# A change to a kernel

A Trainium2 kernel in Tile. Each change is traced through the code before it is run; then its result is given, and at the end why.

## The inputs

From the reference program:

~~~python
D_MODEL = 1024
BATCH = 1
SEQ = 512
DEPTH = 2
MEM_LEN = 256
EPS = 1e-6
NEG_INF = -1e30
FORCE_SCORE = 1e4
CONV_CH = 512
CONV_WIDTH = 31
NSA_HEADS = 8
NSA_KV_GROUPS = 2
NSA_HEAD_DIM = 64
CMP_BLOCK = 32
CMP_STRIDE = 16
CMP_HIDDEN = 256
SLC_BLOCK = 64
N_SELECT = 16
WINDOW = 512
NSA_QBLOCK = 64
MLA_HEADS = 4
Q_RANK = 384
KV_RANK = 256
QK_NOPE = 128
QK_ROPE = 64
V_DIM = 128
ROPE_THETA = 10000.0
ATTN_QBLOCK = 128
REL_BUCKETS = 32
REL_MAX_DIST = 128
XATTN_HEADS = 4
XATTN_HEAD_DIM = 128
FFN_HIDDEN = -(-8 * D_MODEL // (3 * 256)) * 256
IN_SIZES = (2 * CONV_CH, NSA_HEADS * NSA_HEAD_DIM, 6 * NSA_KV_GROUPS * NSA_HEAD_DIM, 3 * NSA_HEADS, Q_RANK, KV_RANK, QK_ROPE, 3 * D_MODEL)
IN_COLS = 2 * CONV_CH + NSA_HEADS * NSA_HEAD_DIM + 6 * NSA_KV_GROUPS * NSA_HEAD_DIM + 3 * NSA_HEADS + Q_RANK + KV_RANK + QK_ROPE + 3 * D_MODEL
kernel_name = 'hybrid_conformer_nsa_mla_block'
~~~

The reference program's inputs, by name, type and shape:

~~~text
x: float32 [1, 512, 1024]
mem: float32 [1, 256, 1024]
positions: int32 [1, 512]
rel_bias: float32 [32, 8]
norm_mix: float32 [2, 1024]
norm_xattn: float32 [2, 1024]
norm_mem: float32 [2, 1024]
norm_ffn: float32 [2, 1024]
norm_final: float32 [1024]
w_in: float32 [2, 1024, 6104]
conv_w: float32 [2, 31, 512]
conv_b: float32 [2, 512]
conv_ln_g: float32 [2, 512]
conv_ln_b: float32 [2, 512]
w_branch_conv: float32 [2, 512, 1024]
cmp_pos_k: float32 [2, 32, 64]
cmp_w1_k: float32 [2, 2048, 256]
cmp_b1_k: float32 [2, 256]
cmp_w2_k: float32 [2, 256, 64]
cmp_pos_v: float32 [2, 32, 64]
cmp_w1_v: float32 [2, 2048, 256]
cmp_b1_v: float32 [2, 256]
cmp_w2_v: float32 [2, 256, 64]
w_branch_nsa: float32 [2, 512, 1024]
mla_norm_q: float32 [2, 384]
mla_norm_kv: float32 [2, 256]
w_uq: float32 [2, 384, 768]
w_ukv: float32 [2, 256, 1024]
w_branch_mla: float32 [2, 512, 1024]
w_out: float32 [2, 1024, 1024]
w_xq: float32 [2, 1024, 512]
w_xkv: float32 [2, 1024, 1024]
w_xo: float32 [2, 512, 1024]
w_gate_up: float32 [2, 1024, 5632]
w_down: float32 [2, 2816, 1024]
~~~

## The kernel

This version passes the check below. Parts that the changes do not touch are left out, as marked.

~~~python
import math
from contextlib import ExitStack, nullcontext
from functools import partial
from itertools import chain, cycle, islice, product as pairs
import concourse.bass as bass
import concourse.tile as tile
from concourse import mybir
from concourse._compat import with_exitstack
F32 = mybir.dt.float32
F32R = mybir.dt.float32r
I32 = mybir.dt.int32
AF = mybir.ActivationFunctionType
OP = mybir.AluOpType
PSUM = bass.MemoryType.PSUM
DRAM = bass.MemoryType.DRAM
L = 2
T = 512
D = 1024
NT = T // 128
KD = D // 128
MEM = 256
EPS = 1e-6
NEG = -1e30
CH = 512
TAPS = 31
HEADS = 8
NCMP = 31
FFN = 2816
NBIAS = 640
Z_A, Z_B, Z_Q = 0, 512, 1024
Z_KC, Z_VC, Z_KS, Z_VS, Z_KW, Z_VW = 1536, 1664, 1792, 1920, 2048, 2176
Z_G, Z_CQ, Z_CKV, Z_KR = 2304, 2328, 2712, 2968
Z_M = 3032
def pieces(value, bits, n):
    out = []
    for _ in range(n - 1):
        e = math.frexp(value)[1]
        step = 2.0 ** (e - bits)
        part = math.floor(value / step) * step
        out.append(part)
        value -= part
    return out + [value]
@with_exitstack
def kernel_body(ctx, tc, x, mem, positions, rel_bias, norm_mix, norm_xattn, norm_mem, norm_ffn, norm_final,
# ... lines 45 to 50 left out
    low = ctx.enter_context(tc.tile_pool(name="low", bufs=1))
    cst = ctx.enter_context(tc.tile_pool(name="cst", bufs=1))
    sb = ctx.enter_context(tc.tile_pool(name="sb", bufs=1))
    odd = ctx.enter_context(tc.tile_pool(name="odd", bufs=1))
    ps = ctx.enter_context(tc.tile_pool(name="ps", bufs=1, space=PSUM))
    dr = ctx.enter_context(tc.tile_pool(name="dr", bufs=1, space=DRAM))
    BUFS = {"op": 36, "P": 6, "PTh": 2, "PTl": 2, "raw": 2, "wh": 3, "wl": 3, "o8": 1, "u": 2, "ca": 4, "BT": 2,
            "st": 16, "st2": 8, "gB": 1, "vec": 1, "kc": 1, "vc": 1, "g24": 1, "rst": 1, "vT": 1, "gm": 2}
    PBUFS = {"mm": 3, "pv": 1, "s": 2, "t": 2}
    ODD = {"u", "st2", "vT", "g24", "rst"}
    def new(tag, shape=(128, 512), dt=F32, name=None):
        return (odd if tag in ODD else sb).tile(list(shape), dt, name=name or tag, tag=tag, bufs=BUFS[tag])
    def bank(tag, name=None):
        return ps.tile([128, 512], F32, name=name or f"ps_{tag}", tag=tag, bufs=PBUFS[tag])
    def f(ap):
        return ap.bitcast(F32)
    end = object()
    def mm3(o, lh, ll, rh, rl, start, stop):
        nc.tensor.matmul(o, lh, rh, start=start, stop=False)
        nc.tensor.matmul(o, lh, rl, start=False, stop=False)
        tick(nc.tensor.matmul(o, ll, rh, start=False, stop=stop))
    def hilo(hi, lo, src, scale=None):
        if scale is None:
            nc.scalar.copy(hi, src)
            nc.vector.tensor_tensor(lo, src, f(hi), op=OP.subtract)
        else:
            nc.scalar.activation(hi, src, AF.Copy, scale=scale)
            nc.vector.scalar_tensor_tensor(lo, src, scale, f(hi), op0=OP.mult, op1=OP.subtract)
    def load(parts):
        raw = new("raw", (128, 2048))
        for view, src in parts(raw):
            nc.sync.dma_start(view, src)
        return raw
    def unit(src, shape):
        n = math.prod(shape)
        h = new("wh", (128, 1024), F32R)
        l = new("wl", (128, 1024), F32R)
        names = " ".join("abc"[:len(shape)])
        kw = dict(zip("abc", shape))
        hv = h[:, :n].rearrange(f"p ({names}) -> p {names}", **kw) if len(shape) > 1 else h[:, :n]
        lv = l[:, :n].rearrange(f"p ({names}) -> p {names}", **kw) if len(shape) > 1 else l[:, :n]
        hilo(hv, lv, src)
        return hv, lv
    def fm_blocks(w, cols, kt):
        per = 2048 // (kt * 128)
        for i in range(0, len(cols), per):
            c = cols[i:i + per]
            n = len(c)
            def parts(raw):
                rv = raw[:, :kt * n * 128].rearrange("p (k c) -> p k c", k=kt)
                j = 0
                while j < n:
                    e = j + 1
                    while e < n and c[e] == c[e - 1] + 128:
                        e += 1
                    yield (rv[:, :, j * 128:e * 128],
                           w[:, c[j]:c[j] + (e - j) * 128].rearrange("(k p) c -> p k c", p=128))
                    j = e
            raw = load(parts)
            rv = raw[:, :kt * n * 128].rearrange("p (k c) -> p k c", k=kt)
            for j in range(n):
                yield unit(rv[:, :, j * 128:(j + 1) * 128], (kt, 128))
    def fm_steps(o, wu, xs, kt, cols=((0, 512),)):
        wh, wl = wu
        for c0, c1 in cols:
            for k in range(kt):
                yield
                xh, xl = xs(k)
                mm3(o[:, c0:c1], wh[:, k, :], wl[:, k, :], xh[:, c0:c1], xl[:, c0:c1], k == 0, k == kt - 1)
    def run(steps):
        for _ in steps:
            pass
    def fm_gemm(*args):
        run(fm_steps(*args))
    mhalf = low.tile([128, 8], F32, name="mhalf")
    nc.vector.memset(mhalf, -0.5)
    warm = low.tile([128, 8], F32, name="warm")
    seen = low.tile([128, 1], F32, name="seen")
# ... lines 129 to 131 left out
    pos_i = low.tile([128, NT], I32, name="pos_i")
    pos_f = low.tile([128, NT], F32, name="pos_f")
    freq = low.tile([128, 56], F32, name="freq")
    ident = cst.tile([128, 128], F32, name="ident")
    ones = cst.tile([128, 128], F32, name="ones")
# ... lines 137 to 140 left out
    xd = dr.tile([T, D], F32, name="xd")
    vd = dr.tile([HEADS, NBIAS], F32, name="vd")
    md = dr.tile([4, 128, 2 * MEM], F32, name="md")
    hTh = cst.tile([128, KD, T], F32R, name="hTh")
    hTl = cst.tile([128, KD, T], F32R, name="hTl")
    def hx(k):
        return hTh[:, k, :], hTl[:, k, :]
    def rows_bcast(src, n):
        return bass.AP(tensor=src.tensor, offset=src.offset, ap=[[0, 128], [1, n]])
    def load_gain(vec):
        g = new("gB", (128, D))
        nc.scalar.dma_start(g, rows_bcast(vec, D))
        return g
    def rstd_of(ss, n):
        r = new("st", (128, 8), name="rs")
        if n == 2:
            nc.vector.scalar_tensor_tensor(r[:, 0:1], ss[:, 0:1], EPS, ss[:, 1:2], op0=OP.add, op1=OP.add)
        else:
            nc.vector.tensor_scalar(r[:, 0:1], ss[:, 0:1], EPS, None, op0=OP.add)
        latest["power"] = nc.gpsimd.tensor_tensor(r[:, 1:2], r[:, 0:1], mhalf[:, 0:1], op=OP.pow)
        return r[:, 1:2]
    def rstd_refined(ss):
        r = new("st", (128, 8), name="rs")
        v, s, a, t, w = (r[:, i:i + 1] for i in range(5))
        nc.vector.scalar_tensor_tensor(v, ss[:, 0:1], EPS, ss[:, 1:2], op0=OP.add, op1=OP.add)
        nc.scalar.activation(s, v, AF.Sqrt)
        nc.vector.reciprocal(a, s)
        nc.vector.scalar_tensor_tensor(t, a, v, a, op0=OP.mult, op1=OP.mult)
        nc.vector.scalar_tensor_tensor(w, t, -3.0, a, op0=OP.add, op1=OP.mult)
        return w
    def square(ss, halves, hn, i):
        hn[i] = new("P", name="hn")
        nc.scalar.activation(hn[i], halves[i], AF.Square, scale=1.0 / 32.0, accum_out=ss[:, i:i + 1])
    def second_squared(halves):
        ss, hn = new("st", (128, 8), name="ss"), {}
        square(ss, halves, hn, 1)
        return ss, hn
    def norm_rows(halves, g, begun=None):
        ss, hn = begun or (new("st", (128, 8), name="ss"), {})
        for i in range(2):
# ... lines 181 to 187 left out
                latest["normed"] = nc.vector.scalar_tensor_tensor(hn[i], xh, r, g[:, i * 512:(i + 1) * 512],
                                                                  op0=OP.mult, op1=OP.mult)
        return [hn[i] for i in range(2)]
    def turn(src, n):
        tp = bank("t")
        for c in range(n):
            nc.tensor.transpose(tp[:, c * 128:(c + 1) * 128], src[:, c * 128:(c + 1) * 128], ident)
        return tp
    def norm_to_hT(halves, g, t, keep=None):
        for turned in norm_then_turn(halves, g, t, keep):
            turned(None)
    def norm_then_turn(halves, g, t, keep=None, begun=None):
        def turned(i, h, product):
            with tc.issue_after(product.ins) if product else nullcontext():
                tp = turn(h, 4).rearrange("p (k c) -> p k c", k=4)
            if keep is not None:
                for dst, k in keep[i]:
                    nc.scalar.copy(dst[:, :, t * 128:(t + 1) * 128], tp[:, k:k + dst.shape[1], :])
            hilo(hTh[:, 4 * i:4 * i + 4, t * 128:(t + 1) * 128], hTl[:, 4 * i:4 * i + 4, t * 128:(t + 1) * 128], tp)
        return [partial(turned, i, h) for i, h in enumerate(norm_rows(halves, g, begun))]
    def turn_next(turns):
        for turned in turns.pop(0) if turns else ():
            turned(latest["product"])
    def first_tokens(x, g, raws):
        keep = tc.keep_in_program_order
        factors, hn, banks, ws = {}, {}, {}, {}
        def factor(t):
            ss = new("st", (128, 8), name="ss")
            hn[t] = [new("P", name="hn") for _ in range(2)]
            for c in range(2):
                keep(nc.scalar.activation(hn[t][c], x(t)[c], AF.Square, scale=1.0 / 32.0, accum_out=ss[:, c:c + 1]))
            r = new("st", (128, 8), name="rs")
            keep(nc.vector.scalar_tensor_tensor(r[:, 0:1], ss[:, 0:1], EPS, ss[:, 1:2], op0=OP.add, op1=OP.add))
            nc.gpsimd.tensor_tensor(r[:, 1:2], r[:, 0:1], mhalf[:, 0:1], op=OP.pow)
            factors[t] = r[:, 1:2]
        def normed(t, c):
            keep(nc.vector.scalar_tensor_tensor(hn[t][c], x(t)[c], factors[t], g[:, c * 512:(c + 1) * 512],
                                                op0=OP.mult, op1=OP.mult))
        def kept_split(hi, lo, src):
            keep(nc.scalar.copy(hi, src))
            keep(nc.vector.tensor_tensor(lo, src, f(hi), op=OP.subtract))
        def turned(t, c):
            k, s = slice(4 * c, 4 * c + 4), slice(t * 128, (t + 1) * 128)
            kept_split(hTh[:, k, s], hTl[:, k, s], turn(hn[t][c], 4).rearrange("p (k c) -> p k c", k=4))
        def weights(i):
            h, lo = (new(w, (128, 1024), F32R)[:, 0:688].rearrange("p (k c) -> p k c", k=2) for w in ("wh", "wl"))
            kept_split(h, lo, raws[i // 2][:, i % 2 * 2:i % 2 * 2 + 2, :])
            return [(2 * i + j, h[:, j, :], lo[:, j, :]) for j in range(2)]
# ... lines 236 to 258 left out
    def show(name, ap, view=None):
        if dbg is not None and name in dbg:
            dst = dbg[name] if view is None else view(dbg[name])
            nc.sync.dma_start(dst, ap)
    cosT = cst.tile([128, NT, 32], F32, name="cosT")
    sinT = cst.tile([128, NT, 32], F32, name="sinT")
    nsinT = cst.tile([128, NT, 32], F32, name="nsinT")
# ... lines 266 to 290 left out
    def bias_rows():
        rb = new("st", (128, 8), name="rb")[0:33]
        nc.vector.memset(rb, NEG)
        nc.sync.dma_start(rb[0:32], rel_bias)
        for c0, c1 in ((0, 512), (512, NBIAS)):
            oh = new("ca", name="oh")
            nc.sync.dma_start(oh[0:33, 0:c1 - c0], c_onehot[:, c0:c1])
            v = bank("s")
            nc.tensor.matmul(v[0:HEADS, 0:c1 - c0], rb, oh[0:33, 0:c1 - c0], start=True, stop=True)
            s = new("ca", name="vs")
            nc.vector.tensor_copy(s[0:HEADS, 0:c1 - c0], v[0:HEADS, 0:c1 - c0])
            nc.scalar.dma_start(vd[:, c0:c1], s[0:HEADS, 0:c1 - c0])
    def back(ap, first, step, n):
        return bass.AP(tensor=ap.tensor, offset=ap.offset + first, ap=[list(x) for x in ap.ap[:-1]] + [[-step, n]])
    def tm_gemm(accs, units, ks, kt, ahead, turns):
        held = []
        def run(group, t):
            for k, wh, wl in group:
                xh, xl = ks(k)
                xh, xl = xh[:, t * 128:(t + 1) * 128], xl[:, t * 128:(t + 1) * 128]
                o = accs[t][:, 0:wh.shape[-1]]
                nc.tensor.matmul(o, xh, wh, start=k == 0, stop=False)
                nc.tensor.matmul(o, xh, wl, start=False, stop=False)
                latest["product"] = nc.tensor.matmul(o, xl, wh, start=False, stop=k == kt - 1)
# ... lines 315 to 326 left out
    def stack_q(dst, src, odd, scale):
        a, b = (slice(64, 128), slice(0, 64)) if odd else (slice(0, 64), slice(64, 128))
        nc.scalar.activation(dst[a], src[a], AF.Copy, scale=scale)
        nc.vector.scalar_tensor_tensor(dst[b], src[a], scale, f(dst[a]), op0=OP.mult, op1=OP.subtract)
    def stack_k(da, db, src, second):
        r = slice(64, 128) if second else slice(0, 64)
        o = slice(0, 64) if second else slice(64, 128)
        nc.scalar.copy(da[r], src[r])
        nc.scalar.copy(da[o], src[r])
        nc.vector.tensor_tensor(db[r], src[r], f(da[r]), op=OP.subtract)
        nc.scalar.copy(db[o], db[r])
    def summed(l):
        W, V = w_gate_up[l], w_down[l]
        n, rows = FFN - 256, 64
        up = {i: dr.tile([512, n], F32, name=f"up{l}_{i}") for i in (0, 2)}
        down = {i: dr.tile([128, FFN // 256, 512], F32, name=f"down{l}_{i}") for i in range(4)}
        def added(s, w):
            for dst, src in ((0, w[1][0]), (2, w[0][0]), (1, w[0][0]), (3, w[0][1])):
                if dst in s:
                    yield s[dst], src, None
            for dst, src in ((0, w[1][1]), (2, w[1][0]), (1, s[0]), (3, s.get(1))):
                if dst in s:
                    yield s[dst], src, OP.add
        def steps():
            for r, c in pairs(range(0, 512, rows), (0, n // 2)):
                yield from added({i: t[r:r + rows, c:c + n // 2] for i, t in up.items()},
                                 [[W[q + r:q + r + rows, o + 256 + c:o + 256 + c + n // 2] for q in (0, 512)]
                                  for o in (0, FFN)])
            for j in range(FFN // 256):
                yield from added({i: t[:, j, :] for i, t in down.items()},
                                 [[V[(2 * j + e) * 128:(2 * j + e + 1) * 128, o:o + 512] for e in range(2)]
                                  for o in (0, 512)])
        return up, down, steps()
    latest = {}
    paced = {"due": 0.0, "rate": 0.0, "issued": 0, "steps": iter(()), "halted": False}
    def tick(product):
        latest["product"] = product
        paced["due"] += paced["rate"]
        if paced["due"] >= 1.0 and not paced["halted"]:
            paced["due"] -= 1.0
            for dst, src, op in islice(paced["steps"], 1):
                paced["issued"] += 1
                d = nc.gpsimd.dma_start(dst, src, accum_op=op) if op else nc.gpsimd.dma_start(dst, src)
                tc.add_manual_dep(d.ins, product.ins.name, mybir.DependencyInfo(
                    mybir.DependencyClass.Sync, mybir.DependencyReason.DATA), reason="paced")
    def mix(l, x_src, g_mix, x_now, more_x, spill_x, turns):
        W = w_in[l]
        def tm_load(k0, n=4, between=lambda: None):
            def parts(raw):
                rv = raw[:, :4 * 344].rearrange("p (k c) -> p k c", k=4)
                for k in range(0, 4, n):
                    for j, c0, c1 in ((0, Z_VS, Z_KW), (128, Z_VW, Z_CQ), (280, Z_KR, Z_M)):
                        yield (rv[:, k:k + n, j:j + c1 - c0],
                               W[(k0 + k) * 128:(k0 + k + n) * 128, c0:c1].rearrange("(k p) c -> p k c", p=128))
                    if k == 0:
                        between()
            return load(parts)[:, :4 * 344].rearrange("p (k c) -> p k c", k=4)
# ... lines 384 to 408 left out
        def x_units():
            n = KD // len(tm_raw)
            for i, rv in enumerate(tm_raw):
                for k in range(0, n, 2):
                    if l == 0 and i * n + k < 6:
                        continue
                    h, lo = unit(rv[:, k:k + 2, :], (2, 344))
                    yield [(i * n + k + j, h[:, j, :], lo[:, j, :]) for j in range(2)]
# ... lines 417 to 434 left out
        V = [new("op", (128, 4, 128), F32R, name="V") for t in range(NT)]
        def rope(dst, src, n, t):
            s4 = src.rearrange("p h (q d) -> p h q d", q=2)
            d4 = dst.rearrange("p h (q d) -> p h q d", q=2)
            tmp = new("P", name="rt")
            nc.vector.tensor_tensor(tmp[:, 0:n * 64].rearrange("p (h d) -> p h d", d=32),
                                    src.rearrange("p h (q d) -> p (h q) d", q=2),
                                    cosT[:, t, None, :].to_broadcast([128, 2 * n, 32]), op=OP.mult)
            nc.vector.tensor_tensor(d4[:, :, 0, :], s4[:, :, 1, :],
                                    nsinT[:, t, None, :].to_broadcast([128, n, 32]), op=OP.mult)
            nc.vector.tensor_tensor(d4[:, :, 1, :], s4[:, :, 0, :],
                                    sinT[:, t, None, :].to_broadcast([128, n, 32]), op=OP.mult)
            nc.vector.tensor_tensor(dst, dst, tmp[:, 0:n * 64].rearrange("p (h d) -> p h d", h=n), op=OP.add)
# ... lines 448 to 488 left out
        for i, wu in enumerate(fm_blocks(W, [Z_CQ, Z_CQ + 128, Z_CQ + 256, Z_CKV, Z_CKV + 128], KD)):
# ... lines 490 to 500 left out
        X = {}
        K2 = {}
        Q2 = [None] * HEADS
        blocks = fm_blocks(W, [Z_KC, Z_KS, Z_KW, Z_VC] + [Z_Q + 128 * i for i in range(4)], KD)
        def projected(then, *args):
            p = bank("mm")
            yield from fm_steps(p, next(blocks), hx, KD)
            then(p, *args)
# ... lines 509 to 529 left out
        def stacked_keys(p, b):
            for g in range(2):
                K2[b, g] = (new("op", dt=F32R), new("op", dt=F32R))
                stack_k(*K2[b, g], p, g == 1)
        def stacked_queries(p, h):
            for o in range(2):
                Q2[h + o] = new("op", dt=F32R)
                stack_q(Q2[h + o], p, o == 1, 0.125)
# ... lines 538 to 568 left out
        def compress_out(i):
# ... lines 570 to 590 left out
            yield
            o = bank("mm")
            if i == 0:
                for k in range(2):
# ... lines 595 to 608 left out
        def pump(n):
            for _ in range(n):
                next(filler, None)
        def until(part):
            while part not in done:
                next(filler)
        def braid(main, other):
            while True:
                for _ in range(2):
                    if next(main, end) is end:
                        return
                    yield
                if next(other, end) is not end:
                    yield
        kn = [None] * 4
        Vm = [None] * NT
        rq = [load(lambda raw: [(raw[:, 0:1152].rearrange("p (k c) -> p k c", k=3),
                                 w_uq[l][:, c:c + 384].rearrange("(k p) c -> p k c", p=128))])
              [:, 0:1152].rearrange("p (k h c) -> p k h c", k=3, h=2) for c in (0, 384)]
# ... lines 628 to 632 left out
        def queries(h0):
            wn = unit(rq[h0 // 2][:, :, :, 0:128], (3, 2, 128))
            for h in range(h0, h0 + 2):
                p = bank(next(idle))
                c = h - h0
                for k in range(3):
                    mm3(p, wn[0][:, k, c, :], wn[1][:, k, c, :], cqT[k][0], cqT[k][1], k == 0, k == 2)
                qn[h] = (new("op", dt=F32R), new("op", dt=F32R))
                hilo(qn[h][0], qn[h][1], p)
# ... lines 642 to 660 left out
        def keys(h):
            p = bank(next(idle))
            for k in range(2):
                c = slice(k * 512 + h * 128, k * 512 + (h + 1) * 128)
                mm3(p, wk[0][0][:, c], wk[0][1][:, c], ckvT[k][0], ckvT[k][1], k == 0, k == 1)
            kn[h] = (new("op", dt=F32R), new("op", dt=F32R))
            kf = new("P", name="kf")
            nc.vector.tensor_tensor(kf, p, rk, op=OP.mult)
            hilo(kn[h][0], kn[h][1], kf)
        def values():
            for t in range(NT):
                p = bank(next(idle))
                s = slice(t * 128, (t + 1) * 128)
                for k in range(2):
                    c = slice(k * 512, (k + 1) * 512)
                    mm3(p, ckvT[k][0][:, s], ckvT[k][1][:, s], wk[1][0][:, c], wk[1][1][:, c], k == 0, k == 1)
                Vm[t] = (new("op", dt=F32R), new("op", dt=F32R))
                hilo(Vm[t][0], Vm[t][1], p, rst[:, 4 + t:5 + t])
# ... lines 679 to 683 left out
        def head_scores(h):
            P = [None] * NT
            for i in range(NT - 1, -1, -1):
                n = (i + 1) * 128
                q = slice(i * 128, (i + 1) * 128)
                S = bank("s")
# ... lines 690 to 732 left out
        def conv_stats(t):
            tp = bank("mm")
            for m in range(4):
                nc.tensor.transpose(tp[:, m * 128:(m + 1) * 128], us[m][:, t * 128:(t + 1) * 128], ident)
# ... lines 737 to 748 left out
        def conv_swish(m):
            tp = bank("mm")
            for t in range(NT):
                nc.tensor.transpose(tp[:, t * 128:(t + 1) * 128], cn[t][:, m * 128:(m + 1) * 128], ident)
            y = new("ca", name="cy")
            th = new("u", (128, T + TAPS - 1), name="cth")
            nc.scalar.activation(y, tp, AF.Identity, bias=lb[:, m:m + 1], scale=lg[:, m:m + 1])
            nc.scalar.activation(th[:, 0:T], tp, AF.Tanh, bias=hb[:, 4 + m:5 + m], scale=hb[:, m:m + 1])
            nc.vector.scalar_tensor_tensor(y, th[:, 0:T], 1.0, y, op0=OP.add, op1=OP.mult)
            cS.append((new("op", dt=F32R), new("op", dt=F32R)))
            hilo(cS[m][0], cS[m][1], y, 0.5)
        def split4(src):
            r = []
            for k in range(4):
                r.append((new("op", dt=F32R), new("op", dt=F32R)))
                hilo(r[k][0], r[k][1], src[k])
            return r
        acc = []
        fin = []
        def merge_steps(b, w, act):
            blocks = fm_blocks(W, [Z_M + b * D + 128 * m for m in range(KD)], KD)
            def gate():
                p = bank("mm")
                yield from fm_steps(p, next(blocks), hx, KD)
                gt = new("gm")
                nc.scalar.activation(gt, p, AF.Tanh, scale=0.5)
                ahead.append(gt)
            ahead = []
            yield from gate()
            for m in range(KD):
                if m + 1 < KD:
                    yield from gate()
                if m % 4 == 0:
                    raw = load(lambda raw: [(raw.rearrange("p (k c) -> p k c", k=4),
                                             w[:, m * 128:m * 128 + 512].rearrange("(k p) c -> p k c", p=128))])
                    rv = raw.rearrange("p (k c) -> p k c", k=4)
# ... lines 785 to 787 left out
                e = m % 2 * 128
                y = bank("mm")
                for k in range(4):
                    yield
                    mm3(y, wh[:, k, e:e + 128], wl[:, k, e:e + 128], act[k][0], act[k][1], k == 0, k == 3)
                gt = ahead.pop(0)
                if b == 2:
                    acc.append(new("op", name="acc"))
# ... lines 796 to 805 left out
        def begin(g, i):
            if g not in tables:
                tables[g] = []
                for r in range(2):
                    tab = new("gB" if g == 1 and r == 0 else "BT", (128, 2, 512))
                    nc.sync.dma_start(tab, bass.AP(tensor=vd.tensor, offset=vd.offset + (4 * g + 2 * r) * NBIAS,
                                                   ap=[[1, 128], [NBIAS, 2], [1, 512]]))
                    tables[g].append(tab)
            return g24[:, i, g * 12:(g + 1) * 12].rearrange("p (h b) -> p h b", b=3), tables[g]
        def compressed_scores(g, i):
# ... lines 816 to 819 left out
            S = bank("s")
# ... lines 821 to 823 left out
            A = new("P", name="Pc")
# ... lines 825 to 844 left out
        def branch_scores(g, i, b, hs):
# ... lines 846 to 853 left out
            P = []
            for h0 in range(0, m, per):
                group = range(h0, min(h0 + per, m))
                S = bank("s")
# ... lines 858 to 878 left out
        def compressed_mix(g, i, P):
# ... lines 880 to 884 left out
            hilo(pc[0:32], pc[32:64], tp[0:32])
            def product():
                until("values")
                pump(2)
                pvs[g, i] = bank("pv")
                nc.tensor.matmul(pvs[g, i], vc[:, g, :], pc, start=True, stop=False)
            yield product
        def branch_mix(g, i, b, hs, P):
            m = len(hs)
            per = 4 // m
            for j0 in range(0, i + 1, per):
# ... lines 896 to 904 left out
                def products(js=js, ph=ph, pl=pl):
                    o = pvs[g, i][:, hs[0] * 128:(hs[0] + m) * 128]
                    last = b == 1 and js[-1] == i and hs[-1] == 3
                    for j in js:
                        c = slice((j - js[0]) * m * 128, (j - js[0] + 1) * m * 128)
                        nc.tensor.matmul(o, V[j][:, 2 * b + g, :], ph[:, c], start=False, stop=False)
                        nc.tensor.matmul(o, V[j][:, 2 * b + g, :], pl[:, c], start=False, stop=last and j == i)
                    if last:
                        mixture(g, i)
                yield products
        def mixture(g, i):
            q = slice(i * 128, (i + 1) * 128)
            pv = pvs[g, i]
            if not o_nsa:
                o_nsa.append(new("o8", (128, 4, T), name="o_nsa"))
            half = new("P", name="oh")
            nc.scalar.copy(half[0:64], pv[64:128])
            hv = half.rearrange("p (m o c) -> p m o c", m=2, o=2)
            vv = pv.rearrange("p (m o c) -> p m o c", m=2, o=2)
            for o in range(2):
                nc.vector.tensor_tensor(o_nsa[0][o * 64:(o + 1) * 64, 2 * g:2 * g + 2, q], vv[0:64, :, o, :],
                                        hv[0:64, :, o, :], op=OP.add)
        def work():
# ... lines 928 to 946 left out
            third = conv_steps(2)
            yield from islice(third, 8)
            next(out_v)
            done.update(("values", "group 1"))
            yield from third
            yield from conv_steps(3)
            jobs = {84 + 3 * t: (conv_stats, t) for t in range(NT)} | {99 + 3 * m: (conv_swish, m) for m in range(4)}
            for n, _ in enumerate(chain(merge_steps(2, w_branch_mla[l], o_mla), merge_steps(0, w_branch_conv[l], cS))):
                if n in jobs:
                    yield
# ... lines 957 to 961 left out
        queries(2)
        kv_raw = load(lambda raw: [(raw.rearrange("p (k c) -> p k c", k=2),
                                    w_ukv[l].rearrange("(k p) c -> p k c", p=128))])
        filler = work()
        means = bank(next(idle))
        for i, q in enumerate(sq):
            for t in range(NT):
                nc.tensor.matmul(means[:, i * 4 + t:i * 4 + t + 1], q[:, t * 128:(t + 1) * 128], ones[:, 0:1],
# ... lines 970 to 988 left out
        def turned(m):
            tp = bank(next(idle))
            for t in range(NT):
                nc.tensor.transpose(tp[:, t * 128:(t + 1) * 128], qrot[t][:, m * 128:(m + 1) * 128], ident)
            for o in range(2):
                qpe[2 * m + o] = new("op", dt=F32R)
                stack_q(qpe[2 * m + o], tp, o == 1, 1.0)
# ... lines 996 to 1010 left out
        def start(n):
            nonlocal started
            while started < min(n, len(units)):
                P = None
                scores, _, args = units[started]
                for P in scores(*args):
                    yield
                ready.append(P)
                started += 1
        paced["rate"] = 0.17
        for _ in start(1):
            pump(3)
        def products():
            pass
        for u, (_, mix, args) in enumerate(units):
            scores = start(u + 2 if u < 3 else u + 3)
            for now in mix(*args, ready[u]):
# ... lines 1028 to 1034 left out
        show(f"o_nsa{l}", o_nsa[0])
        run(filler)
        paced["rate"] = 0.17
        run(merge_steps(1, w_branch_nsa[l], split4([o_nsa[0][:, k, :] for k in range(4)])))
        return fin, vT[:, 173:181]
    def raw_halves():
        return cycle([v[:, i] for v in [new("raw", (128, 2, 1024)) for _ in range(2)] for i in range(2)])
    def row_units(w, kt):
        places = raw_halves()
        for k in range(kt):
            v = next(places)
            nc.sync.dma_start(v, w[k * 128:(k + 1) * 128, :])
            h, lo = unit(v, (1024,))
            yield k, h, lo
    def residual(acts, kt, w, xs, after, tail=2, then={}, quiet=False):
        tags = ("t", "t", "s", "s", "mm", "mm", "mm", "pv")
        accs = [bank(tag) for tag in tags]
        held = []
        def tokens(a, t):
            if len(a.shape) == 3:
                return a[:, t // 2, t % 2 * 128:(t % 2 + 1) * 128]
            return a[:, t * 128:(t + 1) * 128]
        def run(group, t):
            for c in range(2):
                for k, wh, wl in group:
                    xh, xl = (tokens(a, t) for a in acts(k))
                    o = accs[2 * t + c]
                    r = slice(c * 512, (c + 1) * 512)
                    nc.tensor.matmul(o, xh, wh[:, r], start=k == 0, stop=False)
                    nc.tensor.matmul(o, xh, wl[:, r], start=False, stop=False)
                    tick(nc.tensor.matmul(o, xl, wh[:, r], start=False, stop=k == kt - 1))
        for u in row_units(w, kt):
            then.get(u[0], lambda: None)()
            held.append(u)
            if len(held) > tail:
                g = [held.pop(0)]
                for t in range(NT):
                    run(g, t)
        paced["halted"] = quiet
        for t in range(NT):
            run(held, t)
            for c in range(2):
                nc.vector.tensor_tensor(xs[t][c], xs[t][c], accs[2 * t + c], op=OP.add)
            after(t)
        paced["halted"] = False
    def load_x(src, xs, tiles=range(NT), queues=(nc.sync, nc.sync)):
        for t in tiles:
            hs = []
            for c in range(2):
                h = new("op", name="x")
                latest["x"] = queues[c].dma_start(h, src[t * 128:(t + 1) * 128, c * 512:(c + 1) * 512])
                hs.append(h)
            xs.append(hs)
        return xs
    def down_residual(W, sums, kept, xs, more_x, before, after, turns, hold):
        N = len(kept)
# ... lines 1091 to 1094 left out
        def split(v):
            h, lo = (new("op", (128, 2, 256), F32R, name=n)[:, 0:v.shape[1], :] for n in ("th", "tl"))
            hilo(h, lo, v)
            return h, lo
        def fourth(n):
            v = new("P", (128, 2, 256), name="t2")[:, 0:b11[n].shape[1], :]
            nc.vector.scalar_tensor_tensor(v, b11[n], -1.0, b22[n], op0=OP.mult, op1=OP.subtract)
            return split(v)
        parts = [(quarters[0][:, :, low[0]], lambda n: None), (quarters[1][:, :, low[0]], fourth), (sums[1], lambda n: split(b12[n])),
                 (sums[2], lambda n: split(b21[n])), (quarters[1][:, :, low[1]], lambda n: split(b11[n])),
                 (sums[0], lambda n: split(b22[n])), (sums[3], lambda n: None)]
        tags = (("t", "t"), ("s", "s"), ("mm", "mm"), ("mm", "pv"), ("t", "t"), ("s", "s"), ("mm", "mm"))
        U = [None] * 2
        def add(o, a, b, op=OP.add):
            nc.vector.tensor_tensor(o, a, b, op=op)
        def later(o, a, op=OP.add):
            tc.cur_priority += 100000
            add(o, o, a, op)
            tc.cur_priority -= 100000
        def done(i, t, p):
            x, y = xs[t], xs[2 + t]
            if i == 0:
                U[t] = new("op", name="U")
# ... lines 1118 to 1139 left out
        side = e11
        places = latest["places"] = raw_halves()
        for i, (w, ahead) in enumerate(parts):
            accs = [bank(tag) for tag in tags[i]]
            then = []
            def run(n, u, t):
                for k in range(u[0].shape[1]):
                    j = 2 * n + k
                    xh, xl = (v[:, k, t * 128:(t + 1) * 128] for v in side[n])
                    nc.tensor.matmul(accs[t], xh, u[0][:, k, :], start=j == 0, stop=False)
                    nc.tensor.matmul(accs[t], xh, u[1][:, k, :], start=False, stop=False)
                    tick(nc.tensor.matmul(accs[t], xl, u[0][:, k, :], start=False, stop=j == nj - 1))
            held = []
            for n in range(N):
# ... lines 1154 to 1159 left out
                if n + hold < N:
                    for t in range(2):
                        run(*held[0], t)
                    held = []
                elif i < 6 or n == N - 1:
                    for t in range(2):
                        for h in held:
                            run(*h, t)
                    held = []
                if i == 5 and n in (2, 3):
                    turn_next(turns)
            if i == 0:
                more_x()
# ... lines 1173 to 1176 left out
            else:
                side = then
    def spill(xs):
        for t in range(NT):
            for c in range(2):
                nc.gpsimd.dma_start(xd[t * 128:(t + 1) * 128, c * 512:(c + 1) * 512], xs[t][c])
    xin = x[0]
    x_src = xin
    xs = load_x(xin, [], (0,), (nc.sync, nc.scalar))
    with tc.issue_after(latest["x"].ins):
        g_mix = load_gain(norm_mix[0])
        asked = nc.scalar.dma_start(ident, c_ident)
    with tc.issue_after(asked.ins):
        nc.scalar.activation(warm, mhalf, AF.Square)
    sums, down_sums, paced["steps"] = summed(0)
    turns = []
    for l in range(L):
        fin, g_mem = mix(l, x_src, g_mix, lambda t: xs[t], lambda tiles: load_x(xin, xs, tiles), lambda: spill(xs), turns)
        xs = load_x(x_src, [])
        mT = [(new("op", dt=F32R), new("op", dt=F32R)) for _ in range(4)]
        if l == 0:
# ... lines 1198 to 1221 left out
        def mx(k):
            return [w[:, (k % 2) * 256:(k % 2 + 1) * 256] for w in mT[k // 2]]
        g_x = load_gain(norm_xattn[l])
        def normed(t):
            turns.append(norm_then_turn(xs[t], g_x, t))
            if t > 1:
                turn_next(turns)
        residual(lambda k: fin[k], KD, w_out[l], xs, normed)
        show(f"xmix{l}_0", xs[0][0])
        kx = [(new("PTh", dt=F32R, name="kx"), new("PTl", dt=F32R, name="kx")) for _ in range(2)]
        for h, wu in enumerate(fm_blocks(w_xkv[l], [128 * h for h in range(4)], KD)):
            p = bank("mm")
            for k in range(KD):
                a, b = mx(k)
                mm3(p[:, 0:256], wu[0][:, k, :], wu[1][:, k, :], a, b, k == 0, k == KD - 1)
            c = slice((h % 2) * 256, (h % 2 + 1) * 256)
            hilo(kx[h // 2][0][:, c], kx[h // 2][1][:, c], p[:, 0:256])
            turn_next(turns)
        qx = []
        blocks = fm_blocks(w_xq[l], [128 * h for h in range(4)], KD)
        def queries():
            p = bank("mm")
            fm_gemm(p, next(blocks), hx, KD)
            qx.append((new("op", dt=F32R, name="qx"), new("op", dt=F32R, name="qx")))
            hilo(qx[-1][0], qx[-1][1], p)
        sc = 128 ** -0.5
        def probabilities(m):
            P = []
            for i in range(NT):
                q = slice(i * 128, (i + 1) * 128)
                S = bank("s")
# ... lines 1253 to 1270 left out
            return P
        ox = []
        def mixed(m, P):
            for o in range(2):
                h = 2 * m + o
                pv = bank("pv")
                for t in range(2):
                    tp = bank("t")
                    c = o * 256 + t * 128
                    for i in range(NT):
                        nc.tensor.transpose(tp[:, i * 128:(i + 1) * 128], P[i][:, c:c + 128], ident)
                    ph, pl = new("ca", dt=F32R, name="phx"), new("ca", dt=F32R, name="plx")
                    hilo(ph, pl, tp)
                    hc = slice(h * 128, (h + 1) * 128)
                    mm3(pv, vx[t][0][:, hc], vx[t][1][:, hc], ph, pl, t == 0, t == 1)
                ox.append((new("op", dt=F32R, name="ox"), new("op", dt=F32R, name="ox")))
                hilo(ox[h][0], ox[h][1], pv)
        g_f = load_gain(norm_ffn[l])
        queries()
        queries()
        queries()
        P0 = probabilities(0)
        queries()
        vx = [(new("op", dt=F32R, name="vx"), new("op", dt=F32R, name="vx")) for _ in range(2)]
        pm = [bank("mm"), bank("mm")]
        for k0 in range(0, KD, 4):
            raw = load(lambda raw: [(raw.rearrange("p (k c) -> p k c", k=4),
                                     w_xkv[l][k0 * 128:(k0 + 4) * 128, 512:1024].rearrange("(k p) c -> p k c", p=128))])
            rv = raw.rearrange("p (k c) -> p k c", k=4)
            for k1 in range(0, 4, 2):
                wh, wl = unit(rv[:, k1:k1 + 2, :], (2, 512))
                for k2 in range(2):
                    k = k0 + k1 + k2
                    a, b = mx(k)
                    for t in range(2):
                        s = slice(t * 128, (t + 1) * 128)
                        mm3(pm[t], a[:, s], b[:, s], wh[:, k2, :], wl[:, k2, :], k == 0, k == KD - 1)
        for t in range(2):
            hilo(vx[t][0], vx[t][1], pm[t])
        mixed(0, P0)
        P1 = probabilities(1)
        mixed(1, P1)
        hlow = new("o8", (128, 4, 512), name="hlow")
        hhigh = [new("BT", (128, 2, 512), name="hhigh") for _ in range(2)]
        keep = [[(hlow, 0)], [(hhigh[0], 0), (hhigh[1], 2)]]
        last = l == L - 1
        residual(lambda k: ox[k], 4, w_xo[l], xs, lambda t: norm_to_hT(xs[t], g_f, t, keep), quiet=last)
        with tc.issue_after(latest["power"].ins) if last else nullcontext():
            spill(xs)
        show(f"xx{l}_0", xs[0][0])
        assert paced["issued"] >= 64
        paced["rate"] = 0.07
        g_next = load_gain(norm_final if last else norm_mix[l + 1])
        plain = iter(["op"] * 12 + ["u"] * 2 + ["o8"] * 4 + ["BT"] * 4)
        halved = iter(["op"] * 8 + ["ca"] * 4 + ["PTh", "PTl"] * 2 + ["gm"] * 2 + ["h"] * 4)
        quarter = iter([h[:, k:k + 2, 256:512] for h in (hTh, hTl) for k in (0, 2)])
        shared = {"o8": [], "BT": []}
        def home(tags, dt):
            tag = next(tags)
            if tag == "h":
                return next(quarter)
            if tag in shared:
                if not shared[tag]:
                    n = 4 if tag == "o8" else 2
                    t = new(tag, (128, n, 2, 256), dt, name="a4")
                    shared[tag] += [t[:, i] for i in range(n)]
                return shared[tag].pop(0)
            if tag == "u":
                return new("u", (128, T + TAPS - 1), dt, name="au")[:, 0:T].rearrange("p (j c) -> p j c", j=2)
            return new(tag, (128, 2, 256), dt, name="a")
        kept = []
        def act_slot(m):
            if m % 4 == 0:
                kinds = [(plain, F32)] * 2 + [(halved, F32R)] * 2
                if m + 4 <= FFN // 128:
                    group = [[home(*kind) for kind in kinds] for _ in range(2)]
                else:
                    group = [[t[:, i:i + 1, :] for t in (home(*kind) for kind in kinds[::2]) for i in range(2)]
                             for _ in range(2)]
                kept.append(group)
            return [v[:, m % 4 // 2, :] for v in kept[-1][m % 2]]
        def keep_act(m, a, b, sign=1.0):
            d = act_slot(m)
            for i in range(2):
                q = slice(i * 256, (i + 1) * 256)
                nc.vector.scalar_tensor_tensor(d[i], a[:, q], sign, b[:, q], op0=OP.mult, op1=OP.mult)
            hilo(d[2], d[3], d[0])
            if m % 4 == 3 or m == FFN // 128 - 1:
                (b11, b12), (b21, b22) = (h[0:2] for h in kept[-1])
                tc.cur_priority += 100000
                nc.vector.tensor_tensor(b11, b11, b12, op=OP.subtract)
                nc.vector.tensor_tensor(b21, b22, b21, op=OP.subtract)
                nc.vector.tensor_tensor(b21, b21, b11, op=OP.add)
                nc.vector.tensor_tensor(b12, b22, b12, op=OP.subtract)
                tc.cur_priority -= 100000
        q0, q1 = slice(0, 256), slice(256, 512)
        rT = [[None] * 4 for _ in range(4)]
        def token_sums(kk):
            k2 = slice(2 * kk, 2 * kk + 2)
            r11, r12 = hlow[:, k2, q0], hlow[:, k2, q1]
            r21, r22 = hhigh[kk][:, :, q0], hhigh[kk][:, :, q1]
            t = [new("P", (128, 2, 256), name="t") for _ in range(4)]
            tc.cur_priority += 100000
            nc.vector.tensor_tensor(t[0], r11, r12, op=OP.subtract)
            nc.vector.tensor_tensor(t[2], r22, r12, op=OP.subtract)
            nc.vector.scalar_tensor_tensor(t[1], t[0], -1.0, r22, op0=OP.mult, op1=OP.subtract)
            nc.vector.scalar_tensor_tensor(t[3], t[1], -1.0, r21, op0=OP.mult, op1=OP.subtract)
            for i in range(4):
                h, lo = new("op", (128, 2, 256), F32R, name="rh"), new("op", (128, 2, 256), F32R, name="rl")
                hilo(h, lo, t[i])
                for k in range(2):
                    rT[i][2 * kk + k] = h[:, k, :], lo[:, k, :]
            tc.cur_priority -= 100000
        token_sums(0)
        cols = [0, 128, FFN, FFN + 128]
        pg = {}
        for i, wu in enumerate(fm_blocks(w_gate_up[l], cols, KD)):
            m = i % 2
            p = bank("mm")
            fm_gemm(p, wu, hx, KD, ((0, 256), (256, 512)))
            if i < 2:
                s = new("P", name="sg")
                act_ins = nc.scalar.activation(s, p, AF.Silu)
                pg[m] = s
                if i == 0:
                    with tc.issue_after(act_ins.ins):
                        token_sums(1)
            else:
                keep_act(m, pg[m], p)
        def columns(w, c, k0, k1):
            return w[k0 * 128:k1 * 128, c:c + 256].rearrange("(k p) c -> p k c", p=128)
        def product(o, w, j, xs4):
            c = slice(j * 128, (j + 1) * 128)
            for k in range(4):
                xh, xl = xs4(k)
                mm3(o, w[0][:, k, c], w[1][:, k, c], xh, xl, k == 0, k == 3)
        def twice(v):
            return v[:, None, :].to_broadcast([128, 2, 256])
        def halves(v):
            return v.rearrange("p (a b) -> p a b", a=2)
        x11 = lambda k: (hTh[:, k, q0], hTl[:, k, q0])
        x21 = lambda k: (hTh[:, 4 + k, q0], hTl[:, 4 + k, q0])
        x22 = lambda k: (hTh[:, 4 + k, q1], hTl[:, 4 + k, q1])
        side = lambda i: lambda k: rT[i][k]
        W = w_gate_up[l]
        raws = raw_halves()
        def fetch(w, c, k0):
            v = next(raws).rearrange("p (k c) -> p k c", k=4)
            nc.sync.dma_start(v, columns(w, c, k0, k0 + 4))
            return v
        def split(v):
            return unit(v, (4, 256))
        for m in range(2, FFN // 128, 2):
            c = m * 128
            p1 = [bank("mm") for _ in range(2)]
            p26 = [bank("t") for _ in range(2)]
            p75 = [bank("s") for _ in range(2)]
            p43 = [bank("mm"), bank("pv")]
            ka, kb, g = ([new("P", name="k") for _ in range(2)] for _ in range(3))
            gate0 = fetch(W, c, 0)
            u = split(gate0)
            for j in range(2):
                product(p1[j][:, q0], u, j, x11)
                nc.scalar.copy(g[j][:, q0], p1[j][:, q0])
            s01 = fetch(sums[0], c - 256, 0)
            u = split(s01)
            for j in range(2):
                product(p75[j][:, q1], u, j, side(0))
            gate1 = fetch(W, c, 4)
            u = split(gate1)
            nc.vector.tensor_tensor(s01, s01, gate0, op=OP.add)
            for j in range(2):
                product(p26[j][:, q0], u, j, x21)
            u = split(s01)
            nc.vector.tensor_tensor(gate1, gate1, s01, op=OP.add)
            for j in range(2):
                product(p26[j][:, q1], u, j, side(1))
                nc.vector.tensor_tensor(halves(ka[j]), halves(p26[j]), twice(g[j][:, q0]), op=OP.add)
            u = split(gate1)
            for j in range(2):
                product(p43[j][:, q1], u, j, x22)
            u = split(fetch(sums[2], c - 256, 0))
            for j in range(2):
                product(p75[j][:, q0], u, j, side(2))
                nc.vector.tensor_tensor(halves(kb[j]), halves(p75[j]), twice(ka[j][:, q1]), op=OP.add)
                nc.vector.tensor_tensor(ka[j][:, q1], p75[j][:, q1], kb[j][:, q0], op=OP.add)
                nc.scalar.activation(ka[j][:, q0], ka[j][:, q0], AF.Silu)
            u = split(fetch(W, FFN + c, 4))
            for j in range(2):
                product(p43[j][:, q0], u, j, side(3))
                nc.vector.tensor_tensor(g[j], p43[j], kb[j], op=OP.add)
                nc.scalar.activation(g[j][:, q1], g[j][:, q1], AF.Silu)
                keep_act(m + j, g[j], ka[j], -1.0)
        assert not list(paced["steps"])
        if not last:
            sums, next_down, paced["steps"] = summed(1)
            paced["issued"], paced["rate"] = 0, 0.0
            def before(t):
                pass
            def after(t):
                turns.append(norm_then_turn(xs[t], g_next, t, begun=begun.get(t)))
        else:
            def before(t):
                begun[t] = second_squared(xs[t])
                scaled[t] = new("ca", name="xg")
                if t == 2:
                    nc.vector.tensor_tensor(scaled[t], xs[t][1], g_next[:, 512:1024], op=OP.mult)
                else:
                    nc.vector.scalar_tensor_tensor(scaled[t], xs[t][1], -0.5, g_next[:, 512:1024], op0=OP.mult, op1=OP.mult)
                    nc.scalar.activation(warm[:, 0:1], begun[t][0][:, 1:2], AF.Sqrt)
            def after(t):
                rows = slice(t * 128, (t + 1) * 128)
                if t < 2:
                    for c, h in enumerate(norm_rows(xs[t], g_next)):
                        nc.sync.dma_start(out[0, rows, c * 512:(c + 1) * 512], h)
                    return
                ss, hn = begun[t]
                square(ss, xs[t], hn, 0)
                r = rstd_of(ss, 2) if t == 2 else rstd_refined(ss)
                nc.vector.scalar_tensor_tensor(hn[0], xs[t][0], r, g_next[:, 0:512], op0=OP.mult, op1=OP.mult)
                if t == 2:
                    nc.vector.tensor_scalar(g_next[:, 0:512], g_next[:, 0:512], -0.5, None, op0=OP.mult)
                nc.sync.dma_start(out[0, rows, 0:512], hn[0])
                nc.scalar.activation(hn[1], scaled[t], AF.Copy, scale=r)
                nc.scalar.dma_start(out[0, rows, 512:1024], hn[1])
        xs, begun, scaled = [], {}, {}
        down_residual(w_down[l], down_sums, kept, xs, lambda: load_x(xd, xs), before, after, turns, 3 if last else 2)
        if not last:
            down_sums = next_down
        x_src = xd
        g_mix = g_next
_INS = ['x', 'mem', 'positions', 'rel_bias', 'norm_mix', 'norm_xattn', 'norm_mem', 'norm_ffn', 'norm_final',
        'w_in', 'conv_w', 'conv_b', 'conv_ln_g', 'conv_ln_b', 'w_branch_conv',
        'cmp_pos_k', 'cmp_w1_k', 'cmp_b1_k', 'cmp_w2_k', 'cmp_pos_v', 'cmp_w1_v', 'cmp_b1_v', 'cmp_w2_v',
        'w_branch_nsa', 'mla_norm_q', 'mla_norm_kv', 'w_uq', 'w_ukv', 'w_branch_mla', 'w_out',
        'w_xq', 'w_xkv', 'w_xo', 'w_gate_up', 'w_down']
_OUTS = [((1, T, D), 'float32')]
def constants():
# ... lines 1509 to 1525 left out
def kernel(**inputs):
# ... lines 1527 to 1534 left out
    for name, a in given.items():
        a = _np.ascontiguousarray(a)
        arrays[f"in_{name}_dram"] = a
        args.append(nc.dram_tensor(f"in_{name}_dram", a.shape, _mybir.dt.from_np(a.dtype), kind="ExternalInput").ap())
    for i, (shape, dtype) in enumerate(_OUTS):
        dt = _mybir.dt.from_np(_np.dtype(dtype))
        args.append(nc.dram_tensor(f"out_{i}_dram", shape, dt, kind="ExternalOutput").ap())
# ... lines 1542 to 1546 left out
~~~

## The check

Each version is built for the chip and then run in the instruction-level simulator with its race detector on. The run must end, and the outputs must be finite and agree with the reference within bounds. A version can fail by a data race, a semaphore race, a deadlock, NaN or inf, wrong values, a read of memory that it has not written, or a refusal by the build. The simulator fills memory that was never written with NaN and refuses most reads of bytes that still belong to an earlier tile. Tile gives a tile its slot at its first write; tiles of one tag take their slots in the order in which the code first writes them, while other ready work may be reordered; a deadlock over slots is found when the kernel is built.

## Change 1, to the kernel above

~~~diff
--- before.py
+++ after.py
@@ -1314,7 +1314,12 @@
         hhigh = [new("BT", (128, 2, 512), name="hhigh") for _ in range(2)]
         keep = [[(hlow, 0)], [(hhigh[0], 0), (hhigh[1], 2)]]
         last = l == L - 1
-        residual(lambda k: ox[k], 4, w_xo[l], xs, lambda t: norm_to_hT(xs[t], g_f, t, keep), quiet=last)
+        def normed(t):
+            if last and t > 1:
+                turns.extend(norm_then_turn(xs[t], g_f, t, keep))
+            else:
+                norm_to_hT(xs[t], g_f, t, keep)
+        residual(lambda k: ox[k], 4, w_xo[l], xs, normed, quiet=last)
         with tc.issue_after(latest["power"].ins) if last else nullcontext():
             spill(xs)
         show(f"xx{l}_0", xs[0][0])
@@ -1381,13 +1386,28 @@
                 for k in range(2):
                     rT[i][2 * kk + k] = h[:, k, :], lo[:, k, :]
             tc.cur_priority -= 100000
-        token_sums(0)
         cols = [0, 128, FFN, FFN + 128]
         pg = {}
-        for i, wu in enumerate(fm_blocks(w_gate_up[l], cols, KD)):
+        blocks = fm_blocks(w_gate_up[l], cols, KD)
+        firsts = []
+        if last:
+            for wu in islice(blocks, 2):
+                firsts.append((bank("mm"), wu))
+                for k, _ in enumerate(fm_steps(*firsts[-1], hx, KD, ((0, 256),))):
+                    if k in (4, 6):
+                        turns.pop(0)(latest["product"])
+            firsts = [(p, fm_steps(p, wu, hx, KD, ((256, 512),))) for p, wu in firsts]
+        token_sums(0)
+        def blockwise():
+            for p, rest in firsts:
+                run(rest)
+                yield p
+            for wu in blocks:
+                p = bank("mm")
+                fm_gemm(p, wu, hx, KD, ((0, 256), (256, 512)))
+                yield p
+        for i, p in enumerate(blockwise()):
             m = i % 2
-            p = bank("mm")
-            fm_gemm(p, wu, hx, KD, ((0, 256), (256, 512)))
             if i < 2:
                 s = new("P", name="sg")
                 act_ins = nc.scalar.activation(s, p, AF.Silu)
~~~

### Trace

1. The diff in order.
 - Hunk 1: the callback after each token tile of the `w_xo` residual becomes `normed(t)`. For the last layer and t = 2, 3 it stores the turn closures in `turns`. It touches "P" tiles (hn), bank tag "t", `hTh`/`hTl`, `hlow` and `hhigh`.
 - Hunk 2a: `token_sums(0)` moves below the creation of `blocks`.
 - Hunk 2b: for the last layer, the first two gate blocks run on columns 0:256, with `turns.pop(0)` at k = 4 and k = 6. It touches two "mm" banks and two "wh"/"wl" pairs.
 - Hunk 2c: `blockwise()` finishes columns 256:512 and then yields the remaining blocks.

2. Are there exactly four closures, of the right kind? `turns` previously held lists. The `w_out` residual appends four lists and `turn_next` pops two of them (t = 2, 3). The kx loop calls `turn_next` four more times, so `turns` is empty before `w_xo`. At l = 1, `extend` adds (t2,i0), (t2,i1), (t3,i0), (t3,i1), each `partial(turned, i, h)` still wanting `product`. Block 0 pops two and block 1 pops two, each called with `latest["product"]`. `down_residual` later meets an empty list, which `turns.pop(0) if turns else ()` allows.

3. Trips of `fm_steps(..., ((0, 256),))`: the generator yields before each k, with indices 0 to 7. At index 4 the products for k = 0..3 have been traced, and at index 6 those for k = 0..5. Both indices occur in both blocks, so four pops happen. `fm_steps(*firsts[-1], hx, KD, cols)` receives o, wu, xs, kt, cols in that order.

4. Do the first halves read unwritten tokens of `hTh`? They read `xh[:, 0:256]`, which is t = 0 and 1. `norm_to_hT(xs[t], g_f, t, keep)` wrote those inside the residual. The late turns write `t * 128:(t + 1) * 128` for t = 2, 3, columns 256:512. The second halves are lazy generators created afterwards and run only in `run(rest)`, after all four turns. Each write therefore precedes its reads in the traced code, and the tile dependencies carry that order. Stale tokens are ruled out.

5. Does `token_sums(0)` see complete `hlow` and `hhigh`? It reads q1, columns 256:512, which the late turns fill through `nc.scalar.copy(dst[:, :, t * 128:...], ...)`. The call now stands after the loop holding the turns. `token_sums(1)` comes still later, after the first Silu. Had `token_sums(0)` stayed above, it would have read unwritten bytes; the move closes that.

6. Gain tile: "gB" has one buffer, and `g_next = load_gain(norm_final ...)` is traced before the late turns. `norm_then_turn` evaluates `norm_rows(halves, g, begun)` while building its list, and `norm_rows` ends in `return [hn[i] ...]`, so it is no generator. The reads of `g_f` are traced inside the residual. A late turn reads only `h` and `ident`.

7. "P" slots, six. The residual writes hn for t0, t1, t2, t3, eight tiles. The pairs of t0 and t1 are released by transposes traced in the residual, so t2 and t3 hold four slots with two spare. `token_sums(0)` then asks for four; the last two wait for late transposes. Could those transposes wait on the sums? They wait for a product of block 0 or 1, which needs weights, an "mm" bank and tokens 0 and 1, none of which comes from a sum. No cycle follows. `sg` and the second sums come after, as traced.

8. "mm" banks, three. The residual's three mm banks are freed by its adds. Blocks 0 and 1 hold two until their Silu, and block 2 takes the third. Block 3 waits for bank 0, freed by the Silu of `pg[0]`, which follows `run(rest)` of block 0. The late transposes take "t", two banks: each turn's bank is freed by the copies and `hilo`, so four turns rotate through two.

9. "wh"/"wl", three each. `fm_blocks` has per = 2, so one raw load serves both first units. `islice(blocks, 2)` takes two items and leaves the generator paused. Units 0 and 1 stay live until the second halves; unit 2 uses the third slot; unit 3 waits for unit 0, whose last readers are traced before unit 3 is requested. No circular wait.

10. PSUM bits: bank A gets columns 0:256, then bank B 0:256, then A 256:512, then B 256:512. The Trainium skill (PSUM page) says a first matmul clears the written bits of the whole bank on its quadrants, but not the data. By the time A's second half starts, A's first group has finished at k = 7 and adds nothing more. No two groups are open in one bank. The transposes between them go to "t" banks, so their clearing reaches neither A nor B.

11. `issue_after(product.ins)`: the late transposes are queued behind the latest product of the block. That product depends on nothing in `turned`. `hTh` writes may also wait for products that read the same columns and were traced earlier, so the edge points backwards only.

12. Paced transfers: each `mm3` ticks once. The first two blocks still make 2 x 2 x 8 = 32 ticks, so the total before `assert not list(paced["steps"])` is unchanged. The assertion `issued >= 64` precedes the moved work. `spill(xs)` reads `xs`, which late turns do not touch; its anchor `latest["power"]` is set in the eager norm.

13. Names: `blocks` is rebound, and `queries()` captures it, but all four calls are already made. In `blockwise`, `firsts` is the rebound list of (p, generator). For l = 0, `firsts` is empty, every block goes through the old calls in the old order, and `normed` takes `norm_to_hT` for all t. `i` still counts 0 to 3, so `pg[m]` and `keep_act` pair as before.

14. Left-out lines in `norm_rows` hold part of the norm, but its printed return fixes when it runs. The riskiest new access is `token_sums(0)` reading columns 256:512 of `hlow` and `hhigh`, closed by its place after the fourth pop. The second is the held "P", "mm" and "wh" slots, closed in steps 7 to 9. No fault is met, so the forecast is that the version runs with the same values.

Verdict before the run: it passes the check (chance of passing: 90 in 100).

### Result

The version passed the check.

## Why change 1 passed

A near version read memory that it had not written, or went out of bounds:

~~~text
RuntimeError: Attempt to read data for sbuf tensor hlow_15765 (id: 2150) accessed memory that's potentially conflicting with
  - o_nsa_12453 (line 62, id: 1679)
~~~

From that version to this one:

~~~diff
--- before.py
+++ after.py
@@ -1387,18 +1387,18 @@
                     rT[i][2 * kk + k] = h[:, k, :], lo[:, k, :]
             tc.cur_priority -= 100000
-        token_sums(0)
         cols = [0, 128, FFN, FFN + 128]
         pg = {}
         blocks = fm_blocks(w_gate_up[l], cols, KD)
-        begun = []
+        firsts = []
         if last:
             for wu in islice(blocks, 2):
-                begun.append((bank("mm"), wu))
-                for k, _ in enumerate(fm_steps(*begun[-1], hx, KD, ((0, 256),))):
+                firsts.append((bank("mm"), wu))
+                for k, _ in enumerate(fm_steps(*firsts[-1], hx, KD, ((0, 256),))):
                     if k in (4, 6):
                         turns.pop(0)(latest["product"])
-            begun = [(p, fm_steps(p, wu, hx, KD, ((256, 512),))) for p, wu in begun]
+            firsts = [(p, fm_steps(p, wu, hx, KD, ((256, 512),))) for p, wu in firsts]
+        token_sums(0)
         def blockwise():
-            for p, rest in begun:
+            for p, rest in firsts:
                 run(rest)
                 yield p
~~~

The riskiest new access is `token_sums(0)`, which reads `r11, r12 = hlow[:, k2, q0], hlow[:, k2, q1]` and the `q1` columns of `hhigh[0]`. For the last layer, columns 256:512 of these tiles are filled only by the deferred turns of t = 2 and 3, through `nc.scalar.copy(dst[:, :, t * 128:(t + 1) * 128], ...)`. All four turns are traced by `turns.pop(0)(latest["product"])` at `k in (4, 6)` of two blocks. `token_sums(0)` stands after that loop, so the copies are earlier writers that its reads depend on.

The near version called `token_sums(0)` above the loop. `hlow` and `o_nsa` share tag "o8", which has one buffer. With tokens 256:512 not yet copied, those bytes still belonged to `o_nsa`, and the message names this pair: `hlow_15765` against `o_nsa_12453`. The rule comes from the message and the code: a dependency exists only on writes traced before the read.

In the kernel before the change every turn ran inside the residual, which protected the same call. The rename from `begun` to `firsts` does not explain the message: `blockwise()` is exhausted before `xs, begun, scaled = [], {}, {}` rebinds the name. The rename alone was not run.

The trace in hindsight. Step 5 decided it: it placed `token_sums(0)` after the fourth pop and foresaw the read of unwritten bytes if the call stayed above, which is the near version's failure. Recounts agree: four closures, four pops, six "P" slots, and 2 x 2 x 8 = 32 ticks. Steps 2, 6, 12 and 14 lean partly on left-out lines: the turns consumed inside `mix`, and the body of `norm_rows` with its call of `rstd_of`, which sets `latest["power"]`. The pass settles the doubts over slot cycles in steps 7 to 9, since the build found no deadlock. The bit argument of step 10 rests on the code and the PSUM page; the simulator pass adds nothing about the chip.

To carry over. When a change defers the producers of some columns of a tile, check that every reader of those columns, including sums of whole slices, is traced after the last deferred write.
